# A change to a kernel

A Trainium2 kernel in raw Bass. Each change is traced through the code before it is run; then its result is given, and at the end why.

## The inputs

From the reference program:

~~~python
D_MODEL = 1024
BATCH = 1
SEQ = 256
DEPTH = 2
CHUNK = 64
Q_BLOCK = 128
MLA_HEADS = 8
MLA_NOPE = 64
MLA_ROPE = 32
MLA_V = 64
MLA_Q_RANK = 256
MLA_KV_RANK = 128
ROPE_THETA = 10000.0
CONV_GROUPS = 4
CONV_GROUP_WIDTH = 64
CONV_CH = CONV_GROUPS * CONV_GROUP_WIDTH
CONV_WIDTH = 3
SB_HEADS = 4
SB_HEAD_DIM = 64
SB_WIDTH = SB_HEADS * SB_HEAD_DIM
D_MIX = MLA_HEADS * MLA_V + CONV_CH + SB_WIDTH
IN_SIZES = (MLA_Q_RANK, MLA_KV_RANK, MLA_ROPE,
            CONV_CH, CONV_CH, CONV_CH,
            SB_WIDTH, SB_WIDTH, SB_WIDTH)
IN_COLS = sum(IN_SIZES)
IN_SPLITS = tuple(int(v) for v in np.cumsum(IN_SIZES)[:-1])
PEER_HEADS = 8
PEER_N_KEYS = 128
PEER_N_EXPERTS = PEER_N_KEYS * PEER_N_KEYS
PEER_D_KEY = 256
PEER_HALF = PEER_D_KEY // 2
PEER_TOPK = 16
PEER_TOKEN_BLOCK = 128
LN_EPS = 1e-5
RMS_EPS = 1e-6
DEEPNORM_ALPHA = (2.0 * DEPTH) ** 0.25
DEEPNORM_BETA = (8.0 * DEPTH) ** -0.25
NEG_INF = -1e30
GRID_W = 64
CTX_LEN = 256
HEAD_DIM = 64
N_Q_HEADS = 8
def setup_inputs(seed=0):
    out = dict(first_inputs(seed))
    for name, value in second_inputs(seed + 1).items():
        if name != "x":
            out[name + "_2"] = value
    return out
def setup_inputs(seed=0):
    import zlib
    import numpy as np
    out = dict(_drawn_inputs(seed))
    spreads = {}
    factors = {'q_norm_g': 8.0,
     'kv_norm_g': 8.0,
     'norm_pre_mix_2': 2.801,
     'norm_post_mix_2': 2.749,
     'norm_post_ffn_2': 2.94,
     'sink_2': 64.0}
    for name, (base, spread) in spreads.items():
        noise = np.random.default_rng([zlib.crc32(name.encode()), seed]).standard_normal(out[name].shape)
        drawn = base * np.exp(spread * noise) if base else spread * noise
        out[name] = __import__('jax').numpy.asarray(drawn.astype(out[name].dtype))
    for name, factor in factors.items():
        out[name] = (out[name] * factor).astype(out[name].dtype)
    return out
~~~

## The kernel

This version passes the check below. Parts that the changes do not touch are left out, as marked.

~~~python
import itertools
import math
from contextlib import ExitStack
import numpy as np
import concourse.bass as bass
from concourse import mybir
P = 128
D = 1024
DC = D // P
S = 256
NT = S // P
LAYERS = 2
# ... lines 13 to 76 left out
def network(nc, d, out):
# ... lines 78 to 80 left out
    with ctx:
# ... lines 82 to 94 left out
        HT = sb("HT", [P, DC, S])
# ... lines 96 to 102 left out
        ROWS = sb("ROWS", [P, 2, D])
# ... lines 104 to 130 left out
        WK = sb("WORK", [P, 16384])
        def const(name):
            lo, hi = CONST[name]
            return K_[:, lo:hi]
        ident = const("ident")
        def carve(at, n):
            return WK[:, at:at + n]
        ANG = carve(13312, 4 * NT * RH).rearrange("p (v t n) -> p v t n", v=4, t=NT)
        CIN = carve(0, 5 * P).rearrange("p (s c) -> p s c", s=5)
        o = 0
        Q1 = carve(0, 1536).rearrange("p (t n) -> p t n", t=NT)
        K1 = carve(1536, 1536).rearrange("p (t h n) -> p t h n", t=NT, h=H1)
        S1 = carve(0, 3072)
        V1 = carve(3072, 1024).rearrange("p (t h n) -> p t h n", t=NT, h=H1)
        QT1 = carve(4096, 2048).rearrange("p (h s) -> p h s", h=H1)
        QL = carve(4096, NT * LAT).rearrange("p (t n) -> p t n", t=NT)
        KT1 = carve(6144, 2048).rearrange("p (h s) -> p h s", h=H1)
        PT1 = carve(8192, 3072)
        ZS, SP = carve(8192, 1536), carve(9728, 1536)
        ES = carve(11264, 1536)
        CB = carve(12800, 512).rearrange("p (j s) -> p j s", j=2)
        CC = carve(6912, 512).rearrange("p (j s) -> p j s", j=2)
        UU = carve(7424, 2 * (S + 2)).rearrange("p (j s) -> p j s", j=2)
        SQT = carve(14208, 512).rearrange("p (j s) -> p j s", j=2)
        SKZ = carve(14720, 1024).rearrange("p (h s) -> p h s", h=SBH)
        SV = carve(15744, 512).rearrange("p (t n) -> p t n", t=NT)
        RT = carve(13568, 640)
        LNQ = carve(6144, NT * (QR + KVR)).rearrange("p (t n) -> p t n", t=NT)
        LTT = carve(12800, 3 * S).rearrange("p (c s) -> p c s", c=3)
        GROUPS = 4
        GHEADS, GSETS, GP = PH // GROUPS, SETS // GROUPS, PICKS // GROUPS
        PQ = carve(0, 4096).rearrange("p (u s) -> p u s", u=SETS)
        SS = {(l, t): carve(at, 2048).rearrange("p (u n) -> p u n", u=SETS)
              for l, t, at in ((0, 0, 4096), (0, 1, 0), (1, 0, 8320), (1, 1, 8320))}
        TM = carve(10368, GHEADS * 256)
        CD = carve(10880, GHEADS * 256)
        EQ = carve(11392, GP * TOPK)
        SKN = carve(12288, 2048).rearrange("p (h e n) -> p h e n", h=PH, e=2)
        SKT = XN[:, :, :].rearrange("p t n -> p (t n)").rearrange("p (u n) -> p u n", u=SETS)
# ... lines 170 to 221 left out
        filled = sem("filled")
# ... lines 223 to 229 left out
        rows_landed, rows_read = sem("rows_landed"), sem("rows_read")
# ... lines 231 to 246 left out
        def vector_done(g):
            return sum(1 for w_, _ in freed_by[:g] if w_ == "V")
# ... lines 249 to 256 left out
        def mark(kind, p):
            if (kind, p) not in marks:
                marks[kind, p] = sem(f"{kind}_{p}")
            return marks[kind, p]
        banks, order = {}, []
        by_count = {"V": 0, "A": 0}
        def wait_full(eng, name):
            n = banks[name][0]
            eng.wait_ge(filled, n + 1)
            return BK[n % RB]
        def wait_empty(eng, *names):
            for name in names:
                _, by, count = banks[name]
                eng.wait_ge(emptied[by], count)
        stream = []
        passes_b = ["b0", "b1"]
# ... lines 273 to 275 left out
        GATES = {("b0", 0): (0, 1), ("b1", 0): (3, 1), ("c0", 1): (0, 2), ("c0", 2): (3, 4), ("l1", 1): (3, 4)}
        FIRST, SECOND, GATE1, GATE2 = (0, 1, 2, 3), (4, 5, 6, 7), (8, 9), (10, 11)
# ... lines 278 to 287 left out
        def _(pe):
# ... lines 289 to 320 left out
            def load_rows(a, b):
                load([(ROWS[:, 0, :], a.partition_broadcast(P)), (ROWS[:, 1, :], b.partition_broadcast(P))],
                     rows_landed, (rows_read, nrows[0]) if nrows[0] else None)
# ... lines 324 to 331 left out
            def by_tokens(name, by, w, cols, hT, closing=True):
                b = open_bank(name, by)
                K = w.shape[1]
                for t in range(NT):
                    for k in range(K):
                        mm = pe.matmul(b[:, t * 256:t * 256 + cols], hT[:, k, t * P:(t + 1) * P], w[:, k, 0:cols],
                                       start=(k == 0), stop=(k == K - 1))
                last_read(mm, banks[name][0] + 1)
# ... lines 340 to 349 left out
            def ada(p, aw, whos, groups, beside=None):
                for _ in ada_steps(p, aw, whos, groups, beside):
                    pass
            def ada_steps(p, aw, whos, groups, beside=None):
                nw = len(whos)
                src = aw.rearrange("(k p) n -> p k n", p=P)
                groups = list(groups)
                for kind, q in columns_order(groups):
                    half = groups.index(q) % 2
                    if kind == "mr":
                        at = group_column(q)
                        pace(beside and beside(groups.index(q)))
                        b = open_bank(("mr", p, q), "A")
                        for c in range(2):
                            w = weight(src[:, 4 * c:4 * c + 4, at:at + 512])
                            for k in range(4):
                                mm = pe.matmul(b[32 * k:32 * k + 32, :], CACT[:, 4 * c + k, :], w[:, k, :],
                                               start=(c == 0), stop=(c == 1), skip_group_check=True)
                            last_read(mm, c == 1 and banks["mr", p, q][0] + 1)
                        yield
                        continue
                    wait_empty(pe, ("mr", p, q))
                    if q < 8:
                        b = open_bank(("mc", p, q), "A")
                        for j in range(4):
                            mm = pe.matmul(b[:, j * nw:(j + 1) * nw], ROWT[:, half, j * P:(j + 1) * P],
                                           const("who")[:, whos[0]:whos[-1] + 1], start=True, stop=True)
                        mm.then_inc(filled, 1)
                        yield
                        continue
                    for who in (u for u in whos if (p, u) in GATES):
                        b = open_bank(("ga", p, who, (q - 8) // 2, q % 2), "A")
                        pe.matmul(b[:, :], const("who")[:, who:who + 1].to_broadcast([P, P]), ROWT[:, half, :],
                                  start=True, stop=True).then_inc(filled, 1)
                    yield
# ... lines 385 to 387 left out
                    transposes(("hT", p, i, c2), by[c2 % 2],
                               [XN[:, t, (2 * c2 + j) * P:(2 * c2 + j + 1) * P] for j in range(2) for t in range(NT)])
            def wait_hT(p, i):
                wait_empty(pe, *[("hT", p, i, c2) for c2 in range(4)])
            def block1(l):
                p = f"b{l}"
                aw = d["ada_w"][l]
                modulated(p, 0, 1)
                win = d["w_in"][l].rearrange("(k p) n -> p k n", p=P)
                def wch(c0, n):
                    return weight(win[:, :, c0:c0 + n])
                w = wch(0, 256)
                wait_hT(p, 0)
                by_tokens(("ql", p), "A", w, 256, HT)
                by_tokens(("kl", p), "A", wch(256, 160), 160, HT)
# ... lines 403 to 409 stand in the diff
                    for h in range(SBH):
                        mm = pe.matmul(b[:, h * P:(h + 1) * P], SKZ[:, h, kt * P:(kt + 1) * P],
                                       SQT[:, h // 2, qt * P:(qt + 1) * P], start=True, stop=True)
                    mm.then_inc(filled, 1)
                pe.wait_ge(mark("lat", p), 1)
                transposes(("lt", p, 0), "V", [LNQ[:, t, j * P:(j + 1) * P] for j in range(2) for t in range(NT)])
                transposes(("lt", p, 1), "V", [LNQ[:, t, QR:QR + P] for t in range(NT)])
                w = weight(d["w_uq"][l].rearrange("(k p) n -> p k n", p=P))
                wait_empty(pe, ("lt", p, 0), ("lt", p, 1))
                for t in range(NT):
                    for j, (c0, n) in enumerate(((0, 5 * QK), (5 * QK, 3 * QK))):
                        b = open_bank(("uq", p, t, j), "A")
                        for k in range(2):
                            mm = pe.matmul(b[:, 0:n], LTT[:, k, t * P:(t + 1) * P], w[:, k, c0:c0 + n],
                                           start=(k == 0), stop=(k == 1))
                        if t == NT - 1 and j == 1:
                            last_read(mm, banks["uq", p, t, j][0] + 1)
                        else:
                            mm.then_inc(filled, 1)
                w = weight(d["w_ukv"][l].rearrange("(k p) n -> p k n", p=P))
                for t in range(NT):
                    for j in range(2):
                        b = open_bank(("ukv", p, t, j), "V")
                        mm = pe.matmul(b[:, :], LTT[:, 2, t * P:(t + 1) * P], w[:, 0, j * 512:(j + 1) * 512],
                                       start=True, stop=True)
                        if t == NT - 1 and j == 1:
# ... lines 436 to 441 stand in the diff
                pe.wait_ge(mark("spm", p), 1)
                for i in range(3):
                    b = open_bank(("cs", p, i), "V")
                    mm = pe.matmul(b[:, :], const("later"), SP[:, i * 512:(i + 1) * 512], start=True, stop=(i < 2))
                    if i == 2:
                        mm = pe.matmul(b[:, :], const("ones"), SP[:, 512:1024], start=False, stop=True)
                    mm.then_inc(filled, 1)
                pe.wait_ge(mark("rope", p), 1)
                for hp in range(4):
                    transposes(("qT", p, hp), "VA"[hp % 2],
                               [Q1[:, t, h * QK:(h + 1) * QK] for h in (2 * hp, 2 * hp + 1) for t in range(NT)], QK)
                for hp in range(4):
                    transposes(("kT", p, hp), "VA"[hp % 2],
                               [K1[:, t, h, :] for h in (2 * hp, 2 * hp + 1) for t in range(NT)], QK)
                wait_empty(pe, *[(n, p, hp) for n in ("qT", "kT") for hp in range(4)])
# ... lines 457 to 466 left out
                wait_empty(pe, ("sv", p))
                b = open_bank(("so", p), "V")
                for h in range(SBH):
                    c = slice(h * SBD, (h + 1) * SBD)
                    pe.matmul(b[:, c], ES[:, h * P:(h + 1) * P], SV[:, 0, c], start=True, stop=True)
                for h in range(SBH):
                    c = slice(h * SBD, (h + 1) * SBD)
                    o_ = b[:, 256 + h * SBD:256 + (h + 1) * SBD]
                    pe.matmul(o_, ES[:, 512 + h * P:512 + (h + 1) * P], SV[:, 1, c], start=True, stop=False)
                    mm = pe.matmul(o_, ES[:, 1024 + h * P:1024 + (h + 1) * P], SV[:, 0, c], start=False, stop=True)
                mm.then_inc(filled, 1)
                for _ in range(4):
                    next(vectors_1)
# ... lines 480 to 499 left out
                pe.wait_ge(mark("conv", p), 1)
                for j in range(4):
# ... lines 502 to 504 left out
                    by_tokens(("mx", p, j), "V", w, 256, HT)
                load_rows(d["ln1_g"][l], d["ln1_b"][l])
                for _ in vectors_1:
                    pass
# ... lines 509 to 521 left out
                for what, n in score_order:
                    if what == "pq":
                        by_columns(("pq", p, n), "A", weight(wq[:, :, n * 256:(n + 1) * 256]), HT)
                    else:
                        scores(*n)
                    if (what, n) == score_order[2]:
                        for c in range(DC):
                            mm = pe.transpose(HB[:, c * P:(c + 1) * P], HT[:, c, 0:P], ident)
                        mm.then_inc(mark("first", p), 1)
                        for hf in range(2):
                            transposes(("hn", p, hf), "A", [HT[:, 4 * hf + j, P:2 * P] for j in range(4)])
                ada(p, aw, [0], GATE2)
            def by_halves(name, by, src, t, tokens, columns):
                b = open_bank(name, by)
                T = slice(t * P, (t + 1) * P)
                first = True
                for c in range(2):
                    w = weight(src[:, 4 * c:4 * c + 4, :])
                    for at, width in tokens:
                        for k in range(4):
                            mm = pe.matmul(b[:, at:at + width], HT[:, 4 * c + k, T], w[:, k, at:at + width],
                                           start=first, stop=(c == 1 and k == 3), skip_group_check=True)
                            first = False
                    for at in columns:
                        for k in range(4):
                            mm = pe.matmul(b[:, at:at + P], w[:, k, at:at + P], HT[:, 4 * c + k, T],
                                           start=first, stop=(c == 1 and k == 3), skip_group_check=True)
                            first = False
                    last_read(mm, c == 1 and banks[name][0] + 1)
            def tile1(l, t):
                p, q = f"b{l}", (f"b{l}", t)
                aw = d["ada_w"][l]
# ... lines 554 to 621 left out
                ada(p, aw, [0], (GATE1, GATE2)[t])
# ... lines 623 to 638 left out
                pe.wait_ge(mark("conv", p), t + 1)
# ... lines 640 to 649 left out
                for hf in range(2):
                    transposes(("hn", q, hf), "A", [HT[:, 4 * hf + j, T] for j in range(4)])
# ... lines 652 to 663 left out
                if t == 0:
                    ada("c1", d["w_ada_2"][1], [1, 2], FIRST)
# ... lines 666 to 679 left out
            def block2(p, l, who, kv_only=False):
                S2, PT2, WB = S2_[who], PT2_[who], WB_[who]
                V, VA = ("V", "VA") if who == "l" else ("A", "AA")
                if p == "l1":
                    ada("l1", d["w_ada_2"][1], [1], GATE2)
# ... lines 685 to 689 left out
                for i, name in enumerate(todo):
# ... lines 691 to 693 left out
                    by_tokens((name, p), "A", w, 256, HT)
# ... lines 695 to 797 left out
                for j in range(4):
# ... lines 799 to 801 left out
                    by_tokens(("mx", p, j), V, w, 256, HT)
                if p == "l0":
                    ada("l1", d["w_ada_2"][1], [1], GATE1)
# ... lines 805 to 809 left out
                for c in range(NF // 2):
                    bs = []
                    for g, src in enumerate((wg, wu)):
# ... lines 813 to 815 left out
                        for j in range(2):
                            if g == 0:
                                bs.append(open_bank(("gu", p, 2 * c + j), "V"))
                            for k in range(DC):
                                mm = pe.matmul(bs[j][:, g * S:(g + 1) * S], w[:, k, j * P:(j + 1) * P], HT[:, k, :],
# ... lines 821 to 825 left out
                wd = d["w_down_2"][l].rearrange("(c k p) n -> c p k n", p=P, k=2)
                bs = [open_bank(("dn", p, t, hf), V) for t in range(NT) for hf in range(2)]
                wait_empty(pe, ("gu", p, NF - 1))
                for c in range(NF // 2):
                    w = weight(wd[c])
                    for t in range(NT):
                        for hf in range(2):
                            for k in range(2):
                                mm = pe.matmul(bs[2 * t + hf][:, :], GU[:, 2 * c + k, t * P:(t + 1) * P],
                                               w[:, k, hf * 512:(hf + 1) * 512],
                                               start=(c == 0 and k == 0), stop=(c == NF // 2 - 1 and k == 1))
                            if c == NF // 2 - 1 and (t, hf) != (1, 1):
                                mm.then_inc(filled, 1)
                    last_read(mm, c == NF // 2 - 1 and banks["dn", p, 1, 1][0] + 1)
            pe.wait_ge(ident_in, 16)
# ... lines 841 to 849 stand in the diff
            ada("b1", d["ada_w"][1], [0], FIRST, beside=lambda i: gather(0, 0, 0, 10 * i + 64))
            load_rows(d["norm_post_mix_2"][0], d["norm_post_ffn_2"][0])
            c0 = block2("c0", 0, "c")
            next(c0)
            ada("b1", d["ada_w"][1], [0], SECOND)
            load_rows(d["ln2_g"][0], d["ln2_b"][0])
            tile1(1, 0)
            load_rows(d["ln2_g"][0], d["ln2_b"][0])
            tile1(1, 1)
            load_rows(d["ln2_g"][1], d["ln2_b"][1])
            for _ in c0:
                pass
            for _ in block2("c1", 1, "c", kv_only=True):
                pass
            load_rows(d["ln2_g"][1], d["ln2_b"][1])
            ada("l1", d["w_ada_2"][1], [1], SECOND, beside=lambda i: gather(1, 1, 1, PICKS - 6))
            for p, l in (("l0", 0), ("l1", 1)):
                for _ in block2(p, l, "l"):
                    pass
        @block.sync
        def _(sp):
# ... lines 871 to 897 left out
        def _(gp):
# ... lines 899 to 910 left out
            gp.wait_ge(filled, banks["mx", "b0", 3][0] + 1)
            for e, keys in enumerate((d["peer_k1"], d["peer_k2"])):
                gp.dma_start(SKN[:, :, e, :], keys[0].rearrange("h n d -> n h d")).then_inc(mark("skn", "b0"), 16)
# ... lines 914 to 927 left out
        MODS = {"b0": 0, "b1": 0, "c0": 1, "c1": 1, "l0": 2, "l1": 3}
        def stepper(eng, chain):
            n, last = {}, [None]
            def do(ins, s=chain):
                n[s.name] = n.get(s.name, 0) + 1
                ins.then_inc(s, 1)
                last[0] = (s, n[s.name])
            def settle():
                eng.wait_ge(*last[0])
            return do, settle, n
        def two(ap):
            return ap.rearrange("p (t n) -> p t n", t=2)
        @block.scalar
        def _(act):
# ... lines 942 to 946 left out
            def copy(name, out_, src=None, scale=1.0):
                b = wait_full(act, name)
                free(name, A(out_, b[:, :] if src is None else src(b), ACT.Copy, scale=scale))
            def root(p, i, both=False):
                act.wait_ge(mark("var", p), i)
                do(A(SD[:, :, :] if both else SD[:, :, 0], VE[:, :, :] if both else VE[:, :, 0], ACT.Sqrt), mark("std", p))
# ... lines 953 to 962 left out
            def modulate(p, i, chunks=(1, 3)):
                m, sh = MODS[p], (0 if i == 0 else 16)
                for c2 in chunks:
                    b = wait_full(act, ("hT", p, i, c2))
                    for j in range(2):
                        c = 2 * c2 + j
                        ins = A(HT[:, c, :], b[:, j * S:(j + 1) * S], ACT.Identity,
                                bias=MC[:, m, sh + c:sh + c + 1], scale=MC[:, m, sh + 8 + c:sh + 9 + c])
                        free(("hT", p, i, c2), ins) if j else do(ins)
            def ada(p, whos, groups):
                nw, groups = len(whos), list(groups)
                for kind, q in columns_order(groups):
                    half = groups.index(q) % 2
                    if kind == "mr":
                        copy(("mr", p, q), ROWT[:, half, :])
                    elif q < 8:
                        copy(("mc", p, q), CR[:, nw - 1:2 * nw - 1, 4 * q:4 * q + 4],
                             lambda b: b[:, 0:4 * nw].rearrange("p (u n) -> p n u", n=nw))
                    else:
                        for who in (u for u in whos if (p, u) in GATES):
                            at = GATES[p, who][(q - 8) // 2]
                            copy(("ga", p, who, (q - 8) // 2, q % 2), GA[:, at, (q % 2) * 512:(q % 2 + 1) * 512])
                    yield
            def all_of(steps):
                for _ in steps:
# ... lines 988 to 994 stand in the diff
                copy(("kl", p), QL[:, :, 256:LAT], lambda b: two(b[:, :])[:, :, 0:160])
                copy(("cb", p), CB, lambda b: two(b[:, :]))
                copy(("cc", p), CC, lambda b: two(b[:, :]))
                if l == 0:
                    act.wait_ge(mark("angles", "all"), 1)
                    do(A(COS[:, :, :], ANG[:, 1, :, :], ACT.Sin))
                    do(A(SIN[:, :, :], ANG[:, 0, :, :], ACT.Sin), mark("tables", "all"))
                copy(("sq", p), SQT, lambda b: two(b[:, :]), scale=SBD ** -0.5)
                act.wait_ge(mark("zero", p), 1)
                b = wait_full(act, ("sk", p))
# ... lines 1005 to 1011 stand in the diff
                settle()
                do(A(ES, ZS, ACT.Abs))
                settle()
                do(A(ES, ES, ACT.Exp, scale=-1.0))
                settle()
                do(A(ES, ES, ACT.Ln, bias=const("one")), mark("L", p))
# ... lines 1018 to 1023 stand in the diff
                do(A(ES, ZS, ACT.Exp), mark("ew", p))
                for name, dst in (("qT", QT1), ("kT", KT1)):
                    for hp in (1, 3):
                        copy((name, p, hp), dst[0:QK, 2 * hp:2 * hp + 2, :], lambda b: two(b[0:QK, :]))
                for t in range(NT):
                    act.wait_ge(mark("smax", p), t + 1)
                    w = (t + 1) * P
                    for h in range(H1):
                        s_ = S1[:, t * 1024 + h * w:t * 1024 + (h + 1) * w]
                        ins = A(s_, s_, ACT.Exp, bias=MX8[:, t, h:h + 1], accum_out=SUM8[:, t, h:h + 1])
                        do(ins, mark("ex", p)) if h == H1 - 1 else do(ins)
                for _ in range(4):
                    next(vectors_1)
                for t in range(NT):
                    for i in range(1, 2 * (t + 1), 2):
                        copy(("pT", p, t, i), PT1[:, t * 1024 + i * 512:t * 1024 + (i + 1) * 512])
                copy(("cT", p, 1), HT[:, 2:4, :], lambda b: two(b[:, :]))
                next(vectors_1)
                root(p, 3)
                next(vectors_1)
                next(vectors_1)
                next(vectors_1)
                root(p, 4)
                all_of(vectors_1)
# ... lines 1048 to 1051 left out
                for what, n_ in score_order:
                    if what == "pq":
                        copy(("pq", p, n_), PQ[:, 2 * n_:2 * n_ + 2, :], lambda b: two(b[:, :]))
# ... lines 1055 to 1062 left out
                all_of(ada(p, [0], GATE2))
            def tile1(l, t):
# ... lines 1065 to 1067 left out
                def lifted(i):
                    sh = 16 * i
                    for hf in range(2):
                        b = wait_full(act, ("hT", q, i, hf))
                        for j in range(4):
                            c = 4 * hf + j
                            ins = A(HT[:, c, T], b[:, j * P:(j + 1) * P], ACT.Identity,
# ... lines 1075 to 1082 left out
                do(A(UUB[:, :, 2 + t * P:2 + (t + 1) * P], two(b[:, 0:256]), ACT.Copy))
                free(("in", q, 2), A(SQTB, two(b[:, 256:512]), ACT.Copy, scale=SBD ** -0.5))
# ... lines 1085 to 1088 left out
                do(A(z[0:64, :, 0, T], two(b[0:64, 0:256]), ACT.Copy))
                do(A(z[64:P, :, 1, T], two(b[64:P, 0:256]), ACT.Copy))
# ... lines 1091 to 1127 left out
                all_of(ada(p, [0], (GATE1, GATE2)[t]))
                for i in range(2 * (t + 1)):
                    copy(("pT", q, i), PT1B[:, i * 512:(i + 1) * 512])
                copy(("cT", q, 0), HT[:, 0:4, T], lambda b: b[:, :].rearrange("p (c n) -> p c n", c=4))
                copy(("cT", q, 1), HT[:, 6:8, T], lambda b: two(b[:, 0:256]))
# ... lines 1133 to 1152 left out
                if t == 0:
                    all_of(ada("c1", [1, 2], FIRST))
# ... lines 1155 to 1162 left out
            def block2(p, l, who, kv_only=False):
# ... lines 1164 to 1168 left out
                gate2 = ada("l1", [1], GATE2) if p == "l1" else iter(())
                next(gate2, None)
                if p == "l1":
                    root_of_squares("l0", 2)
                else:
                    root(p, 1)
                all_of(gate2)
                act.wait_ge(mark("mod", p), 1)
                modulate(p, 0, chunks)
                for name, dst in (("q0", QKV[:, :, 0:256]), ("q1", QKV[:, :, 256:512]), ("kv", QKV[:, :, 512:768]),
                                  ("u0", UF[:, :, 0:256]), ("u1", UF[:, :, 256:512])):
                    if name == "kv" or not kv_only:
                        copy((name, p), dst, lambda b: two(b[:, :]))
# ... lines 1182 to 1185 left out
                for i in halves:
                    copy(("kT", p, i), KT[:, 2 * i:2 * i + 2, :], lambda b: two(b[:, :]))
                if kv_only:
                    return
                for i in halves:
                    copy(("qT", p, i), QT2[:, 2 * i:2 * i + 2, :], lambda b: two(b[:, :]))
# ... lines 1192 to 1205 left out
                def fourier():
                    for i in range(2):
                        copy(("fo", p, i), HT[:, 4 + 2 * i:6 + 2 * i, :], lambda b: two(b[:, :]))
# ... lines 1209 to 1231 left out
                for i in halves if both else ():
                    copy(("cT", p, i), HT[:, 2 * i:2 * i + 2, :], lambda b: two(b[:, :]))
                if both:
                    for j in range(4):
                        copy(("mx", p, j), XN[:, :, j * 256:(j + 1) * 256], lambda b: two(b[:, :]))
                root(p, 2 if p != "l1" else 1)
                gate1 = ada("l1", [1], GATE1) if p == "l0" else iter(())
                next(gate1, None)
                if both:
                    yield
                    root(p, 3)
                else:
                    root_of_squares(p, 1)
                all_of(gate1)
# ... lines 1246 to 1248 left out
                    b = wait_full(act, ("gu", p, f))
                    if f >= 2:
                        wait_empty(act, ("gu", p, f - 2))
                    do(A(SG[:, f % 2, :], b[:, 0:S], ACT.Silu), mark("sg", p))
                    if f == 17:
                        yield
                if both:
                    for t in range(NT):
                        for hf in range(2):
                            copy(("dn", p, t, hf), XN[:, t, hf * 512:(hf + 1) * 512])
                root(p, {"c0": 4, "l0": 3, "l1": 2}[p])
            c0 = block2("c0", 0, "c")
            copy(("col", 1), COLV[:, 4, :], lambda b: b[:, 0:P])
            settle()
# ... lines 1263 to 1270 stand in the diff
                next(early)
            act.wait_ge(mark("gated", "b0"), 1)
            all_of(early)
            weigh(0, 0)
            all_of(ada("b1", [0], FIRST))
            gelu(0, 0)
            next(c0)
            second = ada("b1", [0], SECOND)
            for _ in range(3):
                next(second)
            root1("b0", 0, 5)
            all_of(second)
            for t in range(NT):
                if t:
                    root1("b0", t, 5 + t)
                weigh(t, 1 - t)
                chain = tile1(1, t)
                next(chain)
                gelu(t, 1 - t)
                all_of(chain)
            root1("b1", 0, 9)
            weigh(1, 1)
            next(c0)
            gelu(1, 1)
            all_of(c0)
            all_of(block2("c1", 1, "c", kv_only=True))
            act.wait_ge(mark("xu", "c0"), 2)
            late = ada("l1", [1], SECOND)
            next(late)
            root1("b1", 1, 10)
            all_of(late)
            for p, l in (("l0", 0), ("l1", 1)):
                all_of(block2(p, l, "l"))
        @block.vector
        def _(ve):
# ... lines 1306 to 1309 left out
            def copy(name, out_, src=None):
                b = wait_full(ve, name)
                free(name, ve.tensor_copy(out_, b[:, :] if src is None else src(b)))
# ... lines 1313 to 1352 left out
            def modulate(p, i):
                m, sh = MODS[p], (0 if i == 0 else 16)
                for c2 in (0, 2):
                    b = wait_full(ve, ("hT", p, i, c2))
                    for j in range(2):
                        c = 2 * c2 + j
                        ins = ve.tensor_scalar(HT[:, c, :], b[:, j * S:(j + 1) * S], MC[:, m, sh + 8 + c:sh + 9 + c],
# ... lines 1360 to 1505 left out
            def stage(l, t, table, plan):
# ... lines 1507 to 1510 left out
                for k in range(ROUNDS):
                    sums(l, t, (k, 1)) if table else dots(p, l, t, (k, 1))
                    for step in plan.get(k, ()):
                        next(step, None)
# ... lines 1515 to 1537 left out
            std_seen = {"b0": 4, "b1": 0}
# ... lines 1539 to 1551 left out
            def scaled_rows(p, t):
                inverse(p, t)
                rows_here()
                do(ve.scalar_tensor_tensor(out=X[:, t, :], in0=X[:, t, :], scalar=MV[:, t, 0:1], in1=ROWS[:, 0, :],
                                           op0=ALU.subtract, op1=ALU.mult))
                settle()
                do(ve.scalar_tensor_tensor(out=X[:, t, :], in0=X[:, t, :], scalar=RSD[:, t, 0:1], in1=ROWS[:, 1, :],
                                           op0=ALU.mult, op1=ALU.add), rows_read)
# ... lines 1560 to 1564 left out
            def tile1(l, t):
# ... lines 1566 to 1611 left out
                do(ve.tensor_tensor(HT[:, 4:6, T], CCB, CBB, ALU.mult), mark("conv", p))
# ... lines 1613 to 1670 left out
                do(ve.scalar_tensor_tensor(out=g, in0=g, scalar=1.0, in1=ROWS[:, t, :], op0=ALU.add, op1=ALU.add), rows_read)
# ... lines 1672 to 1690 left out
            def block1(l):
# ... lines 1692 to 1699 left out
                def finish_gate(half, bias, s):
                    wait_empty(ve, *[("ga", p, 0, half, hf) for hf in range(2)])
                    g = GA[:, gs[half], :]
                    do(ve.scalar_tensor_tensor(out=g, in0=g, scalar=1.0, in1=bias, op0=ALU.add, op1=ALU.add), s)
# ... lines 1704 to 1707 left out
                do(ve.tensor_copy(GA[:, 4, :], ROWS[:, 1, :]))
# ... lines 1709 to 1712 left out
                free(("ch", p), ve.tensor_tensor(UU[:, :, 2:S + 2], two(b[:, :]), CC, ALU.mult))
# ... lines 1714 to 1717 left out
                for j in range(2):
                    do(ve.tensor_scalar(CC[:, j, :], UU[:, j, 0:S], tap(0, j), None, ALU.mult))
                settle()
                for w in (1, 2):
                    for j in range(2):
                        do(ve.scalar_tensor_tensor(out=CC[:, j, :], in0=UU[:, j, w:w + S], scalar=tap(w, j), in1=CC[:, j, :],
# ... lines 1724 to 1728 left out
                        do(ve.bn_stats(ST6[:, t, e, :], QL[:, t, c0:c1]))
                settle()
                for t in range(NT):
                    for e in range(2):
                        do(ve.bn_aggr(MV2[:, t, e, :], ST6[:, t, e, :]))
                settle()
                do(ve.tensor_tensor(VE[:, :, :], MV2[:, :, :, 0], MV2[:, :, :, 0], ALU.mult))
                settle()
                do(ve.scalar_tensor_tensor(out=VE[:, :, :], in0=VE[:, :, :], scalar=RMS_EPS, in1=MV2[:, :, :, 1],
                                           op0=ALU.add, op1=ALU.add), mark("var", p))
                ve.wait_ge(mark("std", p), 2)
                do(ve.reciprocal(RSD[:, :, :], SD[:, :, :]))
                settle()
                for t in range(NT):
# ... lines 1743 to 1751 stand in the diff
                    free(("lt", p, 0), ins) if j else do(ins)
                b = wait_full(ve, ("lt", p, 1))
                free(("lt", p, 1), ve.tensor_scalar(LTT[:, 2, :], b[:, 0:S], COLV[:, l, 50:51], None, ALU.mult))
                ve.wait_ge(mark("L", p), 1)
                do(ve.scalar_tensor_tensor(out=SP, in0=ZS, scalar=0.0, in1=ES, op0=ALU.max, op1=ALU.add))
                settle()
                do(ve.tensor_tensor(ZS, ZS, SP, ALU.subtract))
                settle()
                sbm = const("sbmask").unsqueeze(1).to_broadcast([P, 8, P])
                sp8 = SP[:, 0:1024].rearrange("p (h q) -> p h q", h=8)
                do(ve.tensor_tensor(sp8, sp8, sbm, ALU.mult), mark("spm", p))
                for t in range(NT):
                    for j in range(2):
                        b = wait_full(ve, ("ukv", p, t, j))
                        b4 = b[:, :].rearrange("p (h n) -> p h n", h=4)
                        do(ve.tensor_copy(K1[:, t, 4 * j:4 * j + 4, 0:NOPE], b4[:, :, 0:NOPE]))
                        free(("ukv", p, t, j), ve.tensor_copy(V1[:, t, 4 * j:4 * j + 4, :], b4[:, :, NOPE:NOPE + VD]))
                if l == 0:
                    ve.wait_ge(mark("tables", "all"), 1)
                kr = QL[:, :, QR + KVR:LAT]
                rotate(kr[:, :, 0:RH], kr[:, :, RH:ROPE], COS[:, :, :], SIN[:, :, :],
                       RT[:, 0:NT * RH].rearrange("p (t n) -> p t n", t=NT),
                       RT[:, NT * RH:2 * NT * RH].rearrange("p (t n) -> p t n", t=NT))
                do(ve.tensor_copy(K1[:, :, :, NOPE:QK], kr.unsqueeze(2).to_broadcast([P, NT, H1, ROPE])))
                wait_empty(ve, *[("uq", p, t, j) for t in range(NT) for j in range(2)])
                q4 = Q1.rearrange("p t (h n) -> p t h n", h=H1)
                m = NT * H1 * RH
                rotate(q4[:, :, :, NOPE:NOPE + RH], q4[:, :, :, NOPE + RH:QK],
                       COS[:, :, :].unsqueeze(2).to_broadcast([P, NT, H1, RH]),
                       SIN[:, :, :].unsqueeze(2).to_broadcast([P, NT, H1, RH]),
                       RT[:, 0:m].rearrange("p (t h n) -> p t h n", t=NT, h=H1),
                       RT[:, m:2 * m].rearrange("p (t h n) -> p t h n", t=NT, h=H1))
                do(ve.tensor_copy(RT[:, 0:1], RT[:, 0:1]), mark("rope", p))
                for i in range(3):
                    b = wait_full(ve, ("cs", p, i))
                    c = slice(i * 512, (i + 1) * 512)
                    free(("cs", p, i), ve.tensor_tensor(ZS[:, c], ZS[:, c], b[:, :], ALU.subtract))
                settle()
                do(ve.tensor_copy(RT[:, 0:1], RT[:, 0:1]), mark("arg", p))
# ... lines 1791 to 1796 stand in the diff
                for t in range(NT):
                    per, w = 4 // (t + 1), (t + 1) * P
                    for i in range(H1 // per):
                        b = wait_full(ve, ("s", p, t, i))
                        free(("s", p, t, i), ve.scalar_tensor_tensor(
                            out=S1[:, t * 1024 + i * 512:t * 1024 + (i + 1) * 512].rearrange("p (h n) -> p h n", h=per),
                            in0=b[:, :].rearrange("p (h n) -> p h n", h=per), scalar=QK ** -0.5,
                            in1=const("chunkmask")[:, 2 * P - w:2 * P].unsqueeze(1).to_broadcast([P, per, w]),
                            op0=ALU.mult, op1=ALU.add))
                    settle()
                    do(ve.tensor_reduce(MX8[:, t, :], S1[:, t * 1024:t * 1024 + H1 * w].rearrange("p (h n) -> p h n", h=H1),
                                        AX.X, ALU.max))
                    settle()
                    do(ve.tensor_scalar(MX8[:, t, :], MX8[:, t, :], -1.0, None, ALU.mult), mark("smax", p))
                copy(("so", p), XN[:, :, 512:768], lambda b: two(b[:, :]))
                ve.wait_ge(mark("ex", p), 2)
                do(ve.reciprocal(RS8[:, :, :], SUM8[:, :, :]))
                for t in range(NT):
                    for i in range(0, 2 * (t + 1), 2):
                        copy(("pT", p, t, i), PT1[:, t * 1024 + i * 512:t * 1024 + (i + 1) * 512])
                settle()
                for t in range(NT):
                    b = wait_full(ve, ("mo", p, t))
                    free(("mo", p, t), ve.tensor_tensor(XN[:, t, 0:512].rearrange("p (h n) -> p h n", h=H1),
                                                        b[:, :].rearrange("p (h n) -> p h n", h=H1),
# ... lines 1822 to 1830 stand in the diff
                    free(("mx", p, j), ve.tensor_tensor(XN[:, :, c], two(b[:, :]), over_tiles(GA[:, gs[0], c], 256), ALU.mult))
                    wait_empty(ve, ("mx", p, j))
                    do(ve.scalar_tensor_tensor(out=X[:, :, c], in0=X[:, :, c], scalar=ALPHA, in1=XN[:, :, c],
                                               op0=ALU.mult, op1=ALU.add))
                    if j % 2:
                        settle()
                        for t in range(NT):
                            do(ve.bn_stats(ST4[:, t, j // 2, :], X[:, t, (j // 2) * 512:(j // 2 + 1) * 512]))
                settle()
                layer_norm(p, 3, ST4[:, :, 0:2, :])
                normalise(p, 4, X, LN_EPS, False, XN, mark("y", p))
                finish_mod(p, p, l, 1, False, 0)
                modulate(p, 2)
                for _ in route(p, l, 0, 0):
                    pass
                wait_empty(ve, *[("hn", p, hf) for hf in range(2)])
                ve.wait_ge(mark("first", p), 1)
                choices = (step for t, g in [(0, 1), (0, 2), (0, 3)] + [(1, g) for g in range(GROUPS)] for step in route(p, l, t, g))
                def gate():
                    finish_gate(1, GA[:, 4, :], mark("gated", p))
# ... lines 1851 to 1854 left out
                for _ in choices:
                    pass
            def layer_norm(p, i, parts=None):
                stats(p, i, X, LN_EPS, False, parts)
                rows_here()
                for t in range(NT):
                    do(ve.scalar_tensor_tensor(out=X[:, t, :], in0=X[:, t, :], scalar=MV[:, t, 0:1], in1=ROWS[:, 0, :],
                                               op0=ALU.subtract, op1=ALU.mult))
                settle()
                for t in range(NT):
                    do(ve.scalar_tensor_tensor(out=X[:, t, :], in0=X[:, t, :], scalar=RSD[:, t, 0:1], in1=ROWS[:, 1, :],
                                               op0=ALU.mult, op1=ALU.add), rows_read if t == NT - 1 else v_step)
                settle()
            def gate_rows(p, whos):
                gates = [GATES[p, u] for u in whos]
                wait_empty(ve, *[("ga", p, u, half, hf) for u in whos for half in range(2) for hf in range(2)])
                for op in (ALU.add, ALU.mult):
                    rows_here()
                    for i, gs in enumerate(gates):
                        for half in range(2):
                            do(ve.tensor_tensor(GA[:, gs[half], :], GA[:, gs[half], :], ROWS[:, half, :], op),
                               rows_read if i == len(gates) - 1 and half else v_step)
                    settle()
                    yield
            def gate_row(p, u, half):
# ... lines 1880 to 1882 left out
                do(ve.tensor_tensor(g, g, ROWS[:, 0, :], ALU.add))
                settle()
                do(ve.tensor_tensor(g, g, ROWS[:, 1, :], ALU.mult), rows_read)
# ... lines 1886 to 1896 left out
            def block2(p, l, who, kv_only=False):
# ... lines 1898 to 1939 left out
                if who == "l":
                    copy(("kT", p, 0), KTL[:, 0:2, :], lambda b: two(b[:, :]))
                    copy(("qT", p, 0), QT2[:, 0:2, :], lambda b: two(b[:, :]))
# ... lines 1943 to 1973 left out
                else:
# ... lines 1975 to 1995 left out
                    def values(t):
                        ve.wait_ge(mark("o", p), t + 1)
                        do(ve.tensor_copy(HT[:, 0:4, t * P:(t + 1) * P], OB[:, :].rearrange("p (c n) -> p c n", c=4)), mark("oe", p))
# ... lines 1999 to 2010 left out
                if who == "l":
                    for j in range(4):
# ... lines 2013 to 2015 left out
                        free(("mx", p, j), ve.tensor_tensor(XN[:, :, j * 256:(j + 1) * 256], two(b[:, :]),
# ... lines 2017 to 2073 left out
            def finish(*steps):
                for s in steps:
                    for _ in s:
                        pass
# ... lines 2078 to 2089 left out
            for p, l in (("l0", 0), ("l1", 1)):
                for _ in block2(p, l, "l"):
                    pass
INPUTS = ["x", "c", "positions", "ada_w", "ada_b", "w_in", "q_norm_g", "kv_norm_g", "w_uq", "w_ukv", "conv_w", "w_o",
# ... lines 2094 to 2110 left out
~~~

## The check

Each version is built for the chip and then run in the instruction-level simulator with its race detector on. The run must end, and the outputs must be finite and agree with the reference within bounds. A version can fail by a data race, a semaphore race, a deadlock, NaN or inf, wrong values, a read of memory that it has not written, or a refusal by the build. The simulator fills memory that was never written with NaN and refuses most reads of bytes that still belong to an earlier tile. The race detector takes semaphore waits and drains, with what follows from them, as order. Queue order serves between TensorE's matmuls and transposes, except in the row-tile case below; on another engine it does not order a compute instruction's write after an earlier compute instruction's read, whatever the distance. It also counts as data races, when nothing orders them, two engines on one PSUM bank and 32-partition quadrant, reads included; two matmuls from different row tiles of one tiling mode into one bank and quadrant; and two Pool instructions in which different Q7 cores both read or both write the same 16 partitions, the cores being counted from each operand's start partition. A wait on an engine's compute instruction covers its earlier compute instructions. Most reads of SBUF or PSUM bytes last written under another tensor's name are refused, padding included.

## Change 1, to the kernel above

~~~diff
--- before.py
+++ after.py
@@ -403,7 +403,6 @@
                 load_rows(d["ada_b"][l][2 * D:3 * D], d["ada_b"][l][5 * D:6 * D])
                 for name, c0, by in (("cb", 416, "A"), ("cc", 672, "A"), ("ch", 928, "V"), ("sq", 1184, "A"), ("sk", 1440, "A")):
                     by_columns((name, p), by, wch(c0, 256), HT)
-                by_tokens(("sv", p), "A", wch(1696, 256), 256, HT)
                 wait_empty(pe, ("sq", p), ("sk", p))
                 for i, (kt, qt) in enumerate(((0, 0), (1, 1), (0, 1))):
                     b = open_bank(("z", p, i), "A")
@@ -436,6 +435,7 @@
                             last_read(mm, banks["ukv", p, t, j][0] + 1)
                         else:
                             mm.then_inc(filled, 1)
+                by_tokens(("sv", p), "A", wch(1696, 256), 256, HT)
                 pe.wait_ge(consts_in, 16)
                 vectors_1 = ada_steps(p, aw, [0], GATE1 + SECOND)
                 next(vectors_1)
@@ -841,9 +841,13 @@
             pe.wait_ge(conditions, 16 * 3)
             transposes(("col", 1), "A", [CIN[:, 4, :]])
             pe.wait_ge(mark("cact", "all"), 1)
-            ada("b0", d["ada_w"][0], [0], FIRST)
+            first = ada_steps("b0", d["ada_w"][0], [0], FIRST)
+            for _ in range(5):
+                next(first)
             pe.wait_ge(vectors, 16 * 17)
             transposes(("col", 0), "A", [CIN[:, s, :] for s in range(4)])
+            for _ in first:
+                pass
             block1(0)
             ada("c0", d["w_ada_2"][0], [1, 2], FIRST + SECOND + GATE1 + GATE2, beside=lambda i: gather(0, 0, 0, 6 * i + 8))
             load_rows(d["b_ada_2"][0][2 * D:3 * D], d["b_ada_2"][0][5 * D:6 * D])
@@ -988,7 +992,6 @@
                     pass
             def block1(l):
                 p = f"b{l}"
-                root(p, 1)
                 act.wait_ge(mark("mod", p), 1)
                 modulate(p, 0)
                 copy(("ql", p), QL[:, :, 0:256], lambda b: two(b[:, :]))
@@ -1005,7 +1008,6 @@
                 z = SKZ.rearrange("p (j e) s -> p j e s", e=2)
                 do(A(z[0:64, :, 0, :], two(b[0:64, :]), ACT.Copy))
                 free(("sk", p), A(z[64:P, :, 1, :], two(b[64:P, :]), ACT.Copy))
-                copy(("sv", p), SV, lambda b: two(b[:, :]))
                 root(p, 2, both=True)
                 for i in range(3):
                     copy(("z", p, i), ZS[:, i * 512:(i + 1) * 512])
@@ -1018,6 +1020,7 @@
                 for t in range(NT):
                     for j, (c0, w) in enumerate(((0, 5 * QK), (5 * QK, 3 * QK))):
                         copy(("uq", p, t, j), Q1[:, t, c0:c0 + w], lambda b: b[:, 0:w])
+                copy(("sv", p), SV, lambda b: two(b[:, :]))
                 vectors_1 = ada(p, [0], GATE1 + SECOND)
                 next(vectors_1)
                 act.wait_ge(mark("arg", p), 1)
@@ -1263,8 +1266,12 @@
             act.wait_ge(mark("cleared", "all"), 1)
             do(A(CACT[:, :, 0:3].rearrange("p k r -> p r k"), COLV[:, 4, 0:3 * DC].rearrange("p (r k) -> p r k", r=3), ACT.Silu),
                mark("cact", "all"))
-            all_of(ada("b0", [0], FIRST))
+            first = ada("b0", [0], FIRST)
+            for _ in range(5):
+                next(first)
             copy(("col", 0), COLV[:, 0:4, :], lambda b: b[:, :].rearrange("p (s c) -> p s c", s=4))
+            root("b0", 1)
+            all_of(first)
             block1(0)
             early = ada("c0", [1, 2], FIRST + SECOND + GATE1 + GATE2)
             for _ in range(22):
@@ -1743,9 +1750,6 @@
                     do(ve.tensor_scalar(LNQ[:, t, 0:QR], QL[:, t, 0:QR], RSD[:, t, 0:1], None, ALU.mult))
                     do(ve.tensor_scalar(LNQ[:, t, QR:QR + KVR], QL[:, t, QR:QR + KVR], RSD[:, t, 1:2], None, ALU.mult),
                        mark("lat", p) if t else v_step)
-                wait_full(ve, ("sv", p))
-                do(ve.tensor_tensor(HT[:, 4:6, :], CC, CB, ALU.mult), mark("conv", p))
-                settle()
                 b = wait_full(ve, ("lt", p, 0))
                 for j in range(2):
                     ins = ve.tensor_scalar(LTT[:, j, :], b[:, j * S:(j + 1) * S], COLV[:, l, 48 + j:49 + j], None, ALU.mult)
@@ -1791,6 +1795,8 @@
                 for name, dst in (("qT", QT1), ("kT", KT1)):
                     for hp in (0, 2):
                         copy((name, p, hp), dst[0:QK, 2 * hp:2 * hp + 2, :], lambda b: two(b[0:QK, :]))
+                wait_full(ve, ("sv", p))
+                do(ve.tensor_tensor(HT[:, 4:6, :], CC, CB, ALU.mult), mark("conv", p))
                 ve.wait_ge(mark("ew", p), 1)
                 es8 = ES[:, 0:1024].rearrange("p (h q) -> p h q", h=8)
                 do(ve.tensor_tensor(es8, es8, sbm, ALU.mult), mark("sw", p))
@@ -1822,9 +1828,10 @@
                                                         RS8[:, t, :].unsqueeze(2).to_broadcast([P, H1, VD]), ALU.mult))
                 settle()
                 do(ve.tensor_copy(RT[:, 0:1], RT[:, 0:1]), mark("co", p))
-                finish_gate(0, ROWS[:, 0, :], rows_read)
                 for i in (0, 2):
                     copy(("cT", p, i), HT[:, (0, 0, 6)[i]:(0, 0, 6)[i] + 2, :], lambda b: two(b[:, :]))
+                finish_gate(0, ROWS[:, 0, :], rows_read)
+                settle()
                 for j in range(4):
                     b = wait_full(ve, ("mx", p, j))
                     c = slice(j * 256, (j + 1) * 256)
~~~

### Trace

1. The hunks, in order.
 - PE, block1: `by_tokens(("sv", p), ...)` leaves its place before the `z` matmuls.
 - PE, block1: the same call returns after the `ukv` loop. It touches HT (read), one bank of the ring, `filled` and a weight slot.
 - PE, main: `ada("b0", ..., FIRST)` becomes five steps, then the `col 0` transposes, then the rest.
 - ACT, block1: `root(p, 1)` goes.
 - ACT, block1: the `sv` copy into SV goes from after `sk`.
 - ACT, block1: it returns after the `uq` copies.
 - ACT, main: five steps, the `col 0` copy, `root("b0", 1)`, then the rest.
 - Vector: `wait_full(ve, ("sv", p))`, the CC*CB product with `mark("conv", p)`, and a settle leave their place before the LTT writes.
 - Vector: the wait and the product return after the `qT`/`kT` copies, without the settle.
 - Vector: `finish_gate(0, ...)` moves after the `cT` copies and a settle follows it.

2. PE `sv` move. Does sv still read an intact HT? `by_tokens` reads `hT[:, k, ...]` for every k. The writers of HT between the two modulations in block1 are the conv product (HT[:, 4:6]) and the `cT` copies. The product stands behind `wait_full(ve, ("sv", p))`, and sv is issued before the cT transposes on PE, whose results the copies need. The Trainium skill's TensorE page states that matmuls start and complete in program order. HT is intact at sv.

3. Bank order for sv. PE now opens uq (4 banks, ACT), ukv (4 banks, Vector), sv (ACT). ACT drains uq and then sv, which is the same order. Vector drains ukv without needing sv before it, since its sv wait now comes later. No cycle shows: the ukv copies wait on `L` from ACT, which ACT marks before the uq copies.

4. SV destination. SV is `carve(15744, 512)`, columns 15744 to 16256. SKZ ends at 15744 and RT at 14208, so the later write meets no printed neighbour. The reader is covered by `wait_empty(pe, ("sv", p))` before `so`.

5. PE and ACT, `b0` split. PE runs five steps, the col 0 transposes, then the rest. ACT runs five steps, the `col 0` copy, `root("b0", 1)`, then the rest. The two fill and drain orders match. `root` waits `mark("var", "b0") >= 1`, set by Vector from statistics of X. Whether Vector waits for something of `first` before it is in left-out lines. `block1` is called only as `block1(0)`, so the removed `root(p, 1)` is matched by exactly one new call, and `std` counts stay 1 and then 2.

6. Vector, product move. The moved line is `do(ve.tensor_tensor(HT[:, 4:6, :], CC, CB, ALU.mult), mark("conv", p))`. Its operands are views of WORK:
 - CB = `carve(12800, 512)`: columns 12800 to 13312.
 - CC = `carve(6912, 512)`: columns 6912 to 7424.
 Which writes now fall between the filling of CC and CB and this read? The old place preceded the LTT writes and had a settle after it. The new place follows the LTT writes, the ukv copies, the rotations and the kT copies.

7. CB against LTT. LTT = `carve(12800, 3 * S)` covers 12800 to 13568. Vector writes `LTT[:, j, :]` for j = 0, 1 (12800 to 13312) and `LTT[:, 2, :]` (13312 to 13568). The first two rows cover CB exactly. They run before the product now, so the product multiplies by normalised, transposed latents instead of the gate. Could these writes have been harmless? No line refills CB in between; its only printed writer is the ACT `copy(("cb", p), CB, ...)`, earlier. The values are wrong on every schedule.

8. CC against KT1. KT1 = `carve(6144, 2048)`, viewed as 8 heads of 256, so head h starts at 6144 + 256h. The copies write `dst[0:QK, 2*hp:2*hp+2, :]`:
 - hp 0: 6144 to 6656 (Vector), clear of CC.
 - hp 1: 6656 to 7168 (ACT), overlapping CC at 6912 to 7168.
 - hp 2: 7168 to 7680 (Vector), overlapping CC at 7168 to 7424.
 - hp 3: 7680 to 8192 (ACT), clear of CC.
 Each write covers partitions 0 to QK - 1, and the product reads all 128 partitions.

9. Is the ACT hp 1 write ordered with the Vector read? Vector's steps before the product: `mark("arg", p)`, its qT 0 and 2 and kT 0 and 2 copies, then `wait_full(ve, ("sv", p))`. The copies wait on `filled`, which PE increments. PE fills sv before the kT transposes, so the sv wait is already met and orders nothing new. A `filled` count covering kT 2 shows that PE transposed kT 1, not that ACT copied it out. The first Vector wait on ACT after that is `mark("ew", p)`, which follows the product and which ACT increments before its own qT and kT copies.

10. The other direction: does ACT wait for the product? ACT passes `arg`, does its exponential with `ew`, then copies qT 1, 3 and kT 1, 3, waiting only for `filled`. Its wait on Vector for `smax` comes after. PE's wait on `conv` comes much later, before the mx matmuls. Nothing orders the ACT write at 6912 to 7168 against the Vector read, either way. Under the check this is a data race.

11. The Vector hp 2 copy against the product. Its write to 7168 to 7424 is followed by the product with only the met sv wait between, and no `settle()`. The Trainium skill's VectorE page says that the pipeline flush does not make a same-engine read after write safe and that AWS's compiler treats it as needing a semaphore. This is a second unordered pair on the same product.

12. finish_gate move. It waits for the `ga` banks, updates GA in place with ROWS and is settled before the mx loop reads `GA[:, gs[0], c]`. The cT copies share no bytes with it. The order is sound.

13. Weighing. Two independent faults sit in the moved product. The clobbered CB gives finite wrong values if the run were to end, but the detector meets the unordered ACT write and Vector read in KT1/CC during layer 0, before any output is compared. That pair lacks order on every schedule. All views share the name WORK, so the read of another tensor's bytes is not what triggers. The forecast is a data race.

Verdict before the run: it fails with a data race (chance of passing: 2 in 100).

### Result

The version failed with a data race.

~~~text
RaceCondition: Single-core race (core 0)
READ(WORK) without proper synchronization with prior op WRITE(WORK) which is Activation instruction #42, but this READ is only synchronized with Activation instructions through #40.
Prior Instruction I-10533 : ACT Activation wait:S[filled]>=45 out=[dt.float32@WORK_set+6656:[[16384, 96], [1, 512]]] in=[dt.float32@bank4_set:[[512, 96], [1, 512]], 0, 1, 0] func=ActivationFunctionType.Copy  update:S[emptied_by_scalar]++1
Current Instruction I-11920 : DVE TensorTensor wait:S[filled]>=35 out=[dt.float32@HT_set+1024:[[2048, 128], [1, 512]]] in=[dt.float32@WORK_set+6912:[[16384, 128], [1, 512]], dt.float32@WORK_set+12800:[[16384, 128], [1, 512]]] op=AluOpType.mult  update:S[conv_b0]++1
~~~

## Trying a fix

Steps 8 to 10 found this race: the Activation write at 6656 on 96 partitions is the `kT` copy for hp 1, and the DVE read at 6912 is CC in the moved product. Its other input, 12800, is CB, already lost by step 7. Both operands need saving.

~~~diff
--- before.py
+++ after.py
@@ -1751,4 +1751,6 @@
                     do(ve.tensor_scalar(LNQ[:, t, QR:QR + KVR], QL[:, t, QR:QR + KVR], RSD[:, t, 1:2], None, ALU.mult),
                        mark("lat", p) if t else v_step)
+                do(ve.tensor_tensor(CC, CC, CB, ALU.mult))
+                settle()
                 b = wait_full(ve, ("lt", p, 0))
                 for j in range(2):
@@ -1771,4 +1773,6 @@
                         do(ve.tensor_copy(K1[:, t, 4 * j:4 * j + 4, 0:NOPE], b4[:, :, 0:NOPE]))
                         free(("ukv", p, t, j), ve.tensor_copy(V1[:, t, 4 * j:4 * j + 4, :], b4[:, :, NOPE:NOPE + VD]))
+                wait_full(ve, ("sv", p))
+                do(ve.tensor_copy(HT[:, 4:6, :], CC), mark("conv", p))
                 if l == 0:
                     ve.wait_ge(mark("tables", "all"), 1)
@@ -1796,6 +1800,4 @@
                     for hp in (0, 2):
                         copy((name, p, hp), dst[0:QK, 2 * hp:2 * hp + 2, :], lambda b: two(b[0:QK, :]))
-                wait_full(ve, ("sv", p))
-                do(ve.tensor_tensor(HT[:, 4:6, :], CC, CB, ALU.mult), mark("conv", p))
                 ve.wait_ge(mark("ew", p), 1)
                 es8 = ES[:, 0:1024].rearrange("p (h q) -> p h q", h=8)
~~~

The in-place product settles before LTT reuses CB, and LNQ ends at 6912, clear of CC. Copying CC to HT waits for `sv`, PE's last matmuls on the old HT, and precedes `rope`, which PE awaits before the `kT` transposes; this orders both overlapping KT1 writes. `conv` still counts once. The `sv` wait follows Vector's `ukv` copies, so no printed cycle appears. The `b0` split and the moved gate could still hide a fault in left-out lines. Chance of passing: 88 in 100.

The patched version passed the check.

The run confirms that no race or wrong value remains in the simulator; the patched version was not run on a chip. The patch cures the fault and keeps the late `sv` matmuls. It gives up the product's late place and restores its `settle()`, and adds a copy and Vector's wait for `sv` before the rotations. That wait and copy could also stand after them, directly before the `rope` mark. No run tested the `b0` split or the gate move alone.

## Why change 1 failed

The deciding rule is the check's: semaphore waits and drains, with what follows from them, are what order two engines. Before the change, the product and its settle stood ahead of the LTT writes and long before `rope`, so both operands were read before any view was written over them.

A chip would be harmed: by the code, Vector writes LTT over CB before the product, and KT1 data may replace CC. Not run.

The trace in hindsight. The forecast before the first run was right, and steps 8 to 10 decided it. Step 7's loss of CB under LTT holds by the carve arithmetic but was never reported; the patched version multiplies before LTT is written. Step 11's unsettled Vector hp 2 copy is also unreported, and gone there, since CC is copied to HT before every KT1 copy. Step 5 left open, on left-out lines, what Vector needs before `var`; the patched version keeps that split, which settles that it ends in the simulator.

To carry over. When an instruction is moved later past writes into a shared, carved buffer, list the column range of each operand against every view written in between, on all engines. Then look for a wait or a drain that, with what follows from it, orders each overlapping pair; a wait that an earlier, higher wait on the same semaphore already implies adds none.
